# A change to a kernel

A Trainium2 kernel in raw Bass. Each change is traced through the code before it is run; then its result is given, and at the end why.

## The inputs

From the reference program:

~~~python
D_MODEL = 2048
BATCH = 1
SEQ = 512
DEPTH = 1
DEC_BATCH = 1
DEC_SEQ = 64
PAST_LEN = 1024
CHUNK = 64
N_HEADS = D_MODEL // 256
HEAD_DIM = 128
D_ATTN = N_HEADS * HEAD_DIM
D_CONV = D_MODEL // 2
CONV_WIDTH = 31
Q_BLOCK = 128
EPS = 1e-6
D_IN = 4 * D_ATTN + N_HEADS + 3 * D_CONV + 2 * D_MODEL
kernel_name = "fox_conformer_gated_hybrid_stream_step"
_drawn_inputs = setup_inputs
def setup_inputs(seed: int = 0) -> dict:
    key = jax.random.key(seed)
    ks = jax.random.split(key, 24)
    n = jax.random.normal
    D = D_MODEL
    return {
        "x_prompt": n(ks[0], (BATCH, SEQ, D), jnp.float32),
        "x_sample": n(ks[1], (DEC_BATCH, DEC_SEQ, D), jnp.float32),
        "c_prompt": n(ks[2], (BATCH, D), jnp.float32),
        "c_sample": n(ks[3], (DEC_BATCH, D), jnp.float32),
        "cache_k": n(ks[4], (DEPTH, DEC_BATCH, PAST_LEN, N_HEADS, HEAD_DIM), jnp.float32),
        "cache_v": n(ks[5], (DEPTH, DEC_BATCH, PAST_LEN, N_HEADS, HEAD_DIM), jnp.float32),
        "cache_logf": jax.nn.log_sigmoid(3.0 + 0.5 * n(ks[6], (DEPTH, DEC_BATCH, PAST_LEN, N_HEADS), jnp.float32)),
        "state_conv": 0.5 * n(ks[7], (DEPTH, DEC_BATCH, CONV_WIDTH - 1, D_CONV), jnp.float32),
        "w_ada": 0.3 * D ** -0.5 * n(ks[8], (DEPTH, D, 3 * D), jnp.float32),
        "b_ada": 0.02 * n(ks[9], (DEPTH, 3 * D), jnp.float32),
        "norm_g": 1.0 + 0.05 * n(ks[10], (DEPTH, D), jnp.float32),
        "w_in": D ** -0.5 * n(ks[11], (DEPTH, D, D_IN), jnp.float32),
        "b_f": 3.0 + 0.5 * n(ks[12], (DEPTH, N_HEADS), jnp.float32),
        "q_norm_g": 1.0 + 0.05 * n(ks[13], (DEPTH, HEAD_DIM), jnp.float32),
        "k_norm_g": 1.0 + 0.05 * n(ks[14], (DEPTH, HEAD_DIM), jnp.float32),
        "conv_w": CONV_WIDTH ** -0.5 * n(ks[15], (DEPTH, CONV_WIDTH, D_CONV), jnp.float32),
        "conv_b": 0.02 * n(ks[16], (DEPTH, D_CONV), jnp.float32),
        "conv_ln_g": 1.0 + 0.05 * n(ks[17], (DEPTH, D_CONV), jnp.float32),
        "conv_ln_b": 0.02 * n(ks[18], (DEPTH, D_CONV), jnp.float32),
        "w_oa": D_ATTN ** -0.5 * n(ks[19], (DEPTH, D_ATTN, D), jnp.float32),
        "w_ob": D_CONV ** -0.5 * n(ks[20], (DEPTH, D_CONV, D), jnp.float32),
        "w_out": D ** -0.5 * n(ks[21], (DEPTH, D, D), jnp.float32),
    }
def setup_inputs(seed=0):
    import zlib
    import numpy as np
    out = dict(_drawn_inputs(seed))
    spreads = {}
    factors = {'cache_k': 8.0,
     'cache_v': 8.0,
     'cache_logf': 8.0,
     'state_conv': 3.671,
     'q_norm_g': 8.0,
     'conv_b': 8.0,
     'conv_ln_g': 27.187,
     'conv_ln_b': 64.0}
    for name, (base, spread) in spreads.items():
        noise = np.random.default_rng([zlib.crc32(name.encode()), seed]).standard_normal(out[name].shape)
        drawn = base * np.exp(spread * noise) if base else spread * noise
        out[name] = __import__('jax').numpy.asarray(drawn.astype(out[name].dtype))
    for name, factor in factors.items():
        out[name] = (out[name] * factor).astype(out[name].dtype)
    return out
~~~

## The kernel

This version passes the check below. Parts that the changes do not touch are left out, as marked.

~~~python
from contextlib import ExitStack
import concourse.bass as bass
from concourse import mybir
F32 = mybir.dt.float32
F32R = mybir.dt.float32r
ACT = mybir.ActivationFunctionType
ALU = mybir.AluOpType
AX = mybir.AxisListType
P = 128
D = 2048
KT = D // P
NP = 512
NS = 64
T = NP + NS
HC = T // 2
H = 8
PAST = 1024
CT = PAST // P
QB = NP // P
W = 31
PADW = W - 1
EXT = 2 * PADW + T
ACCW = EXT - PADW
S_ST = PADW + NP
S_U = S_ST + PADW
EPS = 1e-6
SCALE = float(P) ** -0.5
MASKED = -1e30
G_PAST = NP
G_NEW = NP + PAST
GW = NP + PAST + NS
UK = 8
UW = UK * P
FIRST, FIRST_DMA = 1, 16
RING = 4
LEAD = 3
AHEAD = 7
AK = 4
AW = 2 * P
A_TILES = 8
A_STEPS = 2 * A_TILES
EARLY = 2
EW = EARLY * P + H
N_PRE = 4
M_PRE = EARLY + N_PRE // 2
B_TURNS = (2 * KT - H - M_PRE) // 2
N_ADA = RING * KT
N_A = H * A_STEPS
N_B = 4 * B_TURNS
N_C = 2 * KT
D_STEPS = 8
N_D = D_STEPS * KT // 2
PRE0 = N_ADA
# ... lines 54 to 57 left out
N_UNITS = D0 + N_D
CENTRE_TURN = 2
LN_TURN = CENTRE_TURN + H // 2
assert B_TURNS == LN_TURN + H // 2
X, Y, Z, V = 4, 5, 6, 7
def build(nc, a, o):
    ctx = ExitStack()
    with ctx:
        top = [((nc.sbuf_base + 63) // 64) * 64]
        def room(nbytes):
            at = top[0]
            top[0] += (nbytes + 31) // 32 * 32
            return at
        def place(name, shape, at, dt=F32):
            return nc.alloc_sbuf_tensor_at(name, shape, dt, offset=at)
        def sb(name, shape, dt=F32):
            n = 4
            for s in shape[1:]:
                n *= s
            return place(name, shape, room(n), dt)
        TB = T * 4
# ... lines 79 to 81 left out
        ones = sb("ones", [P, P])
        ident = sb("ident", [P, P])
        upto = sb("upto", [P, P])
        after = sb("after", [P, P])
        causal = sb("causal", [P, P])
        eps_c = sb("eps_c", [P, 1])
# ... lines 88 to 99 left out
        b_f = sb("b_f", [P, 5, H])
        z_f = sb("z_f", [P, 5, H])
        e_f = sb("e_f", [P, 5, H])
        logf = sb("logf", [P, 5, H])
# ... lines 104 to 114 left out
        h_hi = place("h_hi", [P, KT, T], h_hi_at, F32R)
        h_lo = place("h_lo", [P, KT, T], h_lo_at, F32R)
        x_t = place("x_t", [P, KT, T], x_at)
# ... lines 118 to 123 left out
        sq_x = place("sq_x", [P, 4, T], s_at)
        rstd_x = place("rstd_x", [P, T], s_at + 4 * TB)
# ... lines 126 to 130 left out
        f_rows = place("f_rows", [H, T], early_at + 4 * KT * EW + 8 * (EW + P))
# ... lines 132 to 169 left out
        ps = ctx.enter_context(nc.psum_tensor("ps", [P, 8, 512], F32))
        g_dram = nc.dram_tensor("g_scratch", [H, GW], F32, kind="Internal").ap()
        gb_dram = nc.dram_tensor("silu_gb_scratch", [H, P, T], F32, kind="Internal").ap()
        m_dram = nc.dram_tensor("sigmoid_m_scratch", [2 * KT, P, T], F32, kind="Internal").ap()
        def sem(name):
            return ctx.enter_context(nc.semaphore(name))
        const_in = sem("const_in")
        x_landed = [sem(f"x_landed{g}") for g in range(4)]
        masks_ready = sem("masks_ready")
        pool_step = sem("pool_step")
        zeroed = sem("zeroed")
        w_landed = [sem(f"w_landed{r}") for r in range(RING)]
        hi_ready, lo_ready, w_used = sem("hi_ready"), sem("lo_ready"), sem("w_used")
        tile_evac = sem("tile_evac")
        silu_c = sem("silu_c")
        sqx_ready, sqx_used = sem("sqx_ready"), sem("sqx_used")
        rstdx_ready, rinv_ready = sem("rstdx_ready"), sem("rinv_ready")
        xn_ready = sem("xn_ready")
        mod_ready = sem("mod_ready")
# ... lines 189 to 192 left out
        early_landed, early_hi_ready, early_lo_ready, early_used = (sem(n) for n in ("early_landed", "early_hi_ready", "early_lo_ready", "early_used"))
        f_rows_ready, f_turned, pre_evac = sem("f_rows_ready"), sem("f_turned"), sem("pre_evac")
        gp_done = sem("gp_done")
        f_done, f_act, logf_ready, logf_stored = sem("f_done"), sem("f_act"), sem("logf_ready"), sem("logf_stored")
        g_done, g_rows_ready, g_stored, g_landed = sem("g_done"), sem("g_rows_ready"), sem("g_stored"), sem("g_landed")
# ... lines 198 to 220 left out
        chain = sem("dve_step")
        def banks(b):
            return ps[:, b:b + 2, 0:HC]
        def halves(ap):
            return ap.rearrange("p (c n) -> p c n", c=2)
        def uses(q):
            return 16 * (q + 1)
        def start(engine, semaphores, first):
            for s in semaphores:
                engine.sem_inc(s, first)
        block = ctx.enter_context(nc.Block())
        @block.sync
        def _(sp):
            start(sp, (k_stored, v_stored, c_stored, gb_stored, cw_landed, *y_stored), FIRST_DMA)
            for dst, src in ((c_in, a["c"]), (b_ada, a["b_ada"]), (norm_g, a["norm_g"]), (qk_g, a["qk_g"]),
                             (ln_gb, a["ln_gb"]), (b_f, a["b_f"]), (logf_past, a["logf_past"])):
                sp.dma_start(dst[:], src).then_inc(const_in, 16)
            def load_unit(n, slot):
                sp.dma_start(w_raw[:, slot], a["w"][n]).then_inc(w_landed[slot], 16)
            for g in range(4):
                sp.dma_start(x_t[:, 4 * g:4 * g + 4], a["x"][:, 4 * g:4 * g + 4]).then_inc(x_landed[g], 16)
            for n in range(RING):
                load_unit(n, n)
            sp.dma_start(w_early[:], a["w_early"]).then_inc(early_landed, 16)
            for n in range(RING, AHEAD):
                sp.wait_ge(lo_ready, n - RING + 1)
                load_unit(n, n % RING)
            with sp.Fori(0, KT) as g:
                for u in range(4):
                    sp.wait_ge(lo_ready, 4 * g + u + AHEAD - RING + 1)
                    load_unit(4 * g + u + AHEAD, (u + AHEAD) % RING)
            def store_pre(k):
                sp.wait_ge(pre_evac, k + 1)
                sp.dma_start(m_dram[H + k], s_m[:]).then_inc(m_stored, 16)
            for u in range(N_PRE):
                sp.wait_ge(lo_ready, PRE0 + u + AHEAD - RING + 1)
                load_unit(PRE0 + u + AHEAD, (u + AHEAD) % RING)
                if u == 1:
                    sp.wait_ge(logf_ready, 1)
                    sp.dma_start(o["logf_p"], logf[:, 0:QB]).then_inc(logf_stored, 16)
                    sp.dma_start(o["logf_s"], logf[NS:P, QB]).then_inc(logf_stored, 16)
                if u >= 1:
                    store_pre(u - 1)
            sp.wait_ge(g_rows_ready, 4)
            sp.dma_start(g_dram, g_rows[:]).then_inc(g_stored, 16)
            sp.wait_ge(g_stored, 16)
            store_pre(M_PRE - 1)
            with sp.Fori(0, H) as i:
                for u in range(A_STEPS):
                    sp.wait_ge(lo_ready, A0 + A_STEPS * i + u + AHEAD - RING + 1)
                    load_unit(A0 + A_STEPS * i + u + AHEAD, (u + AHEAD) % RING)
                    if u == 0:
# ... lines 273 to 299 left out
            def b_turn(t):
                for u in range(4):
                    sp.wait_ge(lo_ready, B0 + 4 * t + u + AHEAD - RING + 1)
                    load_unit(B0 + 4 * t + u + AHEAD, (u + AHEAD) % RING)
                    if u % 2:
                        sp.wait_ge(tile_evac, FIRST + 8 * H + 2 * t + u // 2 + 2)
                        sp.dma_start(m_dram[2 * t + H + M_PRE + u // 2], s_m[:]).then_inc(m_stored, 16)
# ... lines 307 to 324 left out
            def x_ahead(t):
                for r in range(2):
                    sp.wait_ge(y_ready, FIRST + 6 * t)
                    sp.dma_start(x_in[:, r], a["xt"][2 * t + r]).then_inc(xin_landed[r], 16)
            def store_y(t):
                for r in range(2):
                    sp.wait_ge(y_ready, FIRST + 6 * t + 3 * r + 3)
                    sp.dma_start(o["y"][2 * t + r], y_out[:, r]).then_inc(y_stored[r], 16)
# ... lines 333 to 346 left out
        def _(pool):
# ... lines 348 to 363 left out
            def normalised(k):
                pool.tensor_tensor(x_t[:, k], x_t[:, k], rstd_x[:], ALU.mult).then_inc(xn_ready, 1)
            def low_parts(k):
                pool.wait_ge(h_hi_ready, k + 1)
                pool.tensor_tensor(h_lo[:, k], x_t[:, k], h_hi[:, k].bitcast(F32), ALU.subtract).then_inc(h_lo_ready, 1)
                pool.wait_ge(early_hi_ready, k + 1)
                pool.tensor_tensor(early_lo[:, 0:EW], w_early[:, k], early_hi[:, 0:EW].bitcast(F32), ALU.subtract).then_inc(early_lo_ready, 1)
# ... lines 371 to 377 left out
            with pool.Fori(0, H + 1) as i:
                pool.wait_ge(conv_done, 2 * (i + 1))
                pool.wait_ge(summed, FIRST + i)
                pool.tensor_tensor(ch_sum[:], ch_sum[:], cv[:, i], ALU.add).then_inc(summed, 1)
            pool.wait_ge(centred, 1)
            pool.memset(sq_sum[:], 0.0).then_inc(sq_summed, 1)
            with pool.Fori(0, H) as i:
                pool.wait_ge(sqb_ready, i + 1)
                pool.wait_ge(sq_summed, i + 1)
                pool.tensor_tensor(sq_sum[:], sq_sum[:], sq_b[:], ALU.add).then_inc(sq_summed, 1)
        @block.scalar
        def _(act):
            start(act, (sc_evac, tile_evac, pv_evac, qkn_ready), FIRST)
            act.wait_ge(const_in, 16 * 7)
            act.activation(c_silu[:], c_in[:], ACT.Silu).then_inc(silu_c, 1)
            act.wait_ge(zeroed, 1)
            act.wait_ge(silu_c, 1)
            c_hi = c_parts[:, 0:4 * KT].rearrange("p (k r) -> p k r", r=4)[:, :, 0:2]
            act.activation(c_hi, c_silu[:], ACT.Copy).then_inc(silu_c, 1)
            for k in range(KT):
                if k % 4 == 0:
                    act.wait_ge(x_landed[k // 4], 16)
                if k >= 4:
                    act.wait_ge(sqx_used, k - 3)
                act.activation(sq_x[:, k % 4], x_t[:, k], ACT.Square).then_inc(sqx_ready, 1)
            def hi(slot, use, prior=None):
                act.wait_ge(w_landed[slot], use)
                if prior is not None:
                    act.wait_ge(w_used, prior)
                act.activation(w_hi[:, slot], w_raw[:, slot], ACT.Copy).then_inc(hi_ready, 1)
            for n in range(LEAD):
                hi(n, uses(0))
            act.wait_ge(sqx_used, KT)
            act.wait_ge(masks_ready, 1)
            act.activation(halves(rstd_x[:]), banks(X), ACT.Sqrt, scale=1.0 / D, bias=eps_c[:]).then_inc(rstdx_ready, 1)
            act.wait_ge(early_landed, 16)
            act.wait_ge(zeroed, 3)
            def ada_group(g, first=False, k=None):
                for u in range(4):
                    if u == 3:
                        act.wait_ge(w_used, 4 * g + 4)
                        act.activation(ada_rows[:], ps[0:4, 0, 0:AW], ACT.Copy).then_inc(rows_ready, 1)
                    hi((u + LEAD) % RING, uses(g + (u + LEAD) // RING), 4 * g + u if not (first and u == 0) else None)
                    if k is not None and u == 0:
                        h_high(k)
                    if k is not None and u == 1:
                        early_high(k)
            def h_high(k):
                act.wait_ge(h_ready, 2 * k + 2)
                act.activation(h_hi[:, k], x_t[:, k], ACT.Copy).then_inc(h_hi_ready, 1)
            def early_high(k, first=False):
                if not first:
                    act.wait_ge(early_used, k)
                act.activation(early_hi[:, 0:EW], w_early[:, k], ACT.Copy).then_inc(early_hi_ready, 1)
            ada_group(0, first=True)
            early_high(0, first=True)
            ada_group(1)
            ada_group(2)
            h_high(0)
            with act.Fori(3, KT) as g:
                ada_group(g, k=g - 2)
            for k in range(KT - 2, KT):
                h_high(k)
                early_high(k)
            def pre_hi(u):
                hi((u + LEAD) % RING, uses((PRE0 + u + LEAD) // RING), PRE0 + u)
            def pre_out(k, bank):
                if k:
                    act.wait_ge(m_stored, 16 * k)
                act.activation(halves(s_m[:]), banks(bank), ACT.Sigmoid).then_inc(pre_evac, 1)
            act.wait_ge(f_done, 1)
            act.activation(halves(f_rows[:]), ps[0:H, 2:4, 0:HC], ACT.Copy).then_inc(f_rows_ready, 1)
            pre_hi(0)
            act.wait_ge(tile_evac, FIRST + 1)
            act.activation(e_f[:], z_f[:], ACT.Abs).then_inc(f_act, 1)
            act.wait_ge(f_act, 1)
            act.activation(e_f[:], e_f[:], ACT.Exp, scale=-1.0).then_inc(f_act, 1)
            act.wait_ge(f_act, 2)
            act.activation(e_f[:], e_f[:], ACT.Ln, bias=ones[:, 0:1]).then_inc(f_act, 1)
            pre_hi(1)
            act.wait_ge(early_used, KT)
            pre_out(0, 4)
            pre_hi(2)
            pre_out(1, 6)
            pre_out(2, 2)
            pre_hi(3)
            act.wait_ge(w_used, PRE0 + N_PRE)
            pre_out(3, 4)
            act.wait_ge(g_stored, 16)
            with act.Fori(0, H) as i:
                def evac(t, dst, func):
                    return act.activation(dst, banks(2 * (t % 2)), func)
                def norm_root(n, bank):
                    act.wait_ge(ss_done, 2 * i + n + 1)
                    act.wait_ge(qkn_ready, FIRST + 2 * i + n)
                    act.activation(halves(rs[:]), banks(bank), ACT.Sqrt, scale=1.0 / P, bias=eps_c[:]).then_inc(std_ready, 1)
                def exp(j):
                    act.wait_ge(prep_done, 5 * i + j + 1)
                    s = s_p[:, j % 2, 0:P * (j + 1)] if j < QB else s_s[0:NS]
                    m = P if j < QB else NS
                    act.activation(s, s, ACT.Exp, bias=stat_neg[0:m, j:j + 1], accum_out=stat_sum[0:m, j:j + 1]).then_inc(exp_done, 1)
                def probs_t(j):
                    act.wait_ge(tr_done, 5 * i + j + 1)
                    act.activation(p_t[:, 0:j + 1].rearrange("p j q -> p (j q)"), ps[:, Z, 0:P * (j + 1)], ACT.Copy).then_inc(pt_ready, 1)
                for u in range(A_STEPS):
                    hi((u + LEAD) % RING, uses(A0 // 4 + 4 * i + (u + LEAD) // RING), A0 + A_STEPS * i + u)
                    if u == 2:
                        evac(0, halves(qn[:]), ACT.Copy).then_inc(tile_evac, 1)
                        act.wait_ge(tile_evac, FIRST + 8 * i + 2)
                        act.activation(sq[:], qn[:], ACT.Square).then_inc(sq_ready, 1)
                    if u == 3:
# ... lines 489 to 536 left out
            def b_turn(t, work=lambda r: None):
                for r in range(2):
                    for u in (2 * r, 2 * r + 1):
                        hi((u + LEAD) % RING, uses(B0 // 4 + t + (u + LEAD) // RING), B0 + 4 * t + u)
                    work(r)
                    act.wait_ge(w_used, B0 + 4 * t + 2 * r + 2)
                    act.wait_ge(m_stored, 16 * (H + M_PRE + 2 * t + r))
                    act.activation(halves(s_m[:]), banks(2 * r), ACT.Sigmoid).then_inc(tile_evac, 1)
# ... lines 545 to 552 left out
                def squares(r):
                    c = 2 * (t - CENTRE_TURN) + r
                    act.activation(ya_hi[:, c], y_a[:, c], ACT.Copy).then_inc(ya_hi_ready, 1)
                    act.wait_ge(centred, c + 2)
                    act.wait_ge(sq_summed, c + 1)
                    act.activation(sq_b[:], cv[:, c + 1], ACT.Square).then_inc(sqb_ready, 1)
# ... lines 559 to 562 left out
                def silus(r):
                    c = 2 * (t - LN_TURN) + r
                    act.wait_ge(scaled, c + 1)
                    act.activation(cv[:, c + 1], cv[:, c + 1], ACT.Silu, scale=ln_cur[:, 0:1], bias=ln_cur[:, 1:2]).then_inc(ln_silu, 1)
# ... lines 567 to 576 left out
            def gate_rows(t):
                act.wait_ge(w_used, D0 + D_STEPS * t + 5)
                act.activation(ada_rows[:], ps[0:4, X, 0:AW], ACT.Copy).then_inc(rows_ready, 1)
# ... lines 580 to 589 left out
        def _(dve):
            start(dve, (yb_ready, merged, y_ready, mg_lo_ready, u_ready), FIRST)
            base, turn, per, k = [0], [None], [0], [0]
            def step(ins):
                ins.then_inc(chain, 1)
                k[0] += 1
                dve.wait_ge(chain, base[0] + k[0] if turn[0] is None else turn[0] * per[0] + base[0] + k[0])
            def enter(i, n):
                base[0], k[0] = base[0] + k[0], 0
                turn[0], per[0] = i, n
            def leave(turns, first=0):
                assert k[0] == per[0], (k[0], per[0])
                base[0], k[0], turn[0] = base[0] + turns * per[0], 0, None
            dve.memset(c_parts[:].bitcast(F32), 0.0).then_inc(zeroed, 1)
            dve.memset(early_hi[:].bitcast(F32), 0.0).then_inc(zeroed, 1)
            dve.memset(early_lo[:].bitcast(F32), 0.0).then_inc(zeroed, 1)
            dve.wait_ge(masks_ready, 1)
            dve.tensor_tensor(pick[:], ident[0:4, 0:2], ident[0:4, 2:4], ALU.add).then_inc(pick_ready, 1)
            dve.wait_ge(silu_c, 2)
            c_part = c_parts[:, 0:4 * KT].rearrange("p (k r) -> p k r", r=4)
            dve.tensor_tensor(c_part[:, :, 2:4], c_silu[:], c_part[:, :, 0:2].bitcast(F32), ALU.subtract).then_inc(parts_ready, 1)
            def lo(ready, slot):
                dve.wait_ge(hi_ready, ready)
                dve.tensor_tensor(w_lo[:, slot], w_raw[:, slot], w_hi[:, slot].bitcast(F32), ALU.subtract).then_inc(lo_ready, 1)
            for n in range(LEAD):
                lo(n + 1, n)
            dve.wait_ge(rstdx_ready, 1)
            dve.reciprocal(rstd_x[:], rstd_x[:]).then_inc(rinv_ready, 1)
            dve.wait_ge(gp_done, 1)
            for bank, at in ((6, G_PAST), (7, G_PAST + 512)):
                dve.tensor_copy(g_rows[:, at:at + 512], ps[0:H, bank, :]).then_inc(g_rows_ready, 1)
            def h_tile(k):
                m = 2 * k
                dve.wait_ge(cols_done, k + 1)
                dve.tensor_scalar(mod[:, m], ps[:, 1, 0:2], b_ada[:, bass.ds(m, 1)], None, ALU.add).then_inc(mod_ready, 1)
                step(dve.tensor_scalar(mod[:, m + 1], ps[:, 1, 2:4], b_ada[:, bass.ds(m + 1, 1)], 1.0, ALU.add, ALU.add))
                dve.tensor_scalar(mod[:, m + 1], mod[:, m + 1], norm_g[:, bass.ds(k, 1)], None, ALU.mult).then_inc(mod_ready, 1)
                dve.wait_ge(mod_ready, m + 2)
                dve.wait_ge(xn_ready, k + 1)
                for lo_, hi_, s in ((0, NP, 0), (NP, T, 1)):
                    dve.tensor_scalar(x_t[:, k, lo_:hi_], x_t[:, k, lo_:hi_], mod[:, m + 1, s:s + 1],
                                      mod[:, m, s:s + 1], ALU.mult, ALU.add).then_inc(h_ready, 1)
            def ada_los(g, work=False):
                for u in range(4):
                    lo(4 * g + u + LEAD + 1, (u + LEAD) % RING)
                    if work and u == 2:
                        h_tile(g - 1)
            ada_los(0)
            with dve.Fori(1, KT) as g:
                enter(g - 1, 1)
                ada_los(g, True)
                leave(KT - 1)
            h_tile(KT - 1)
            def pre_lo(u):
                lo(PRE0 + u + LEAD + 1, (u + LEAD) % RING)
            pre_lo(0)
            dve.wait_ge(f_turned, 1)
            dve.tensor_tensor(z_f[:], ps[:, 1, 0:5 * H].rearrange("p (t h) -> p t h", h=H), b_f[:], ALU.add).then_inc(tile_evac, 1)
            dve.wait_ge(f_act, 3)
            dve.scalar_tensor_tensor(out=logf[:], in0=z_f[:], scalar=0.0, in1=e_f[:], op0=ALU.min, op1=ALU.subtract).then_inc(logf_ready, 1)
            pre_lo(1)
            dve.wait_ge(g_done, 1)
            for bank, at, n in ((0, 0, NP), (1, G_NEW, NS)):
                dve.tensor_scalar(g_rows[:, at:at + n], ps[0:H, bank, 0:n], -1.0, None, ALU.mult).then_inc(g_rows_ready, 1)
            pre_lo(2)
            pre_lo(3)
            dve.wait_ge(g_stored, 16)
            def conv_step(taps, out):
                for w in taps:
                    if w == 0:
                        step(dve.tensor_scalar(acc[:], ext[:, 0:ACCW], conv_w[:, 0:1], conv_w[:, W:W + 1], ALU.mult, ALU.add))
                    elif w < W - 1:
                        step(dve.scalar_tensor_tensor(out=acc[:], in0=ext[:, w:w + ACCW], scalar=conv_w[:, w:w + 1],
                                                      in1=acc[:], op0=ALU.mult, op1=ALU.add))
                    else:
                        for a0, n, c0 in ((0, NP, 0), (S_ST, NS, NP)):
                            dve.scalar_tensor_tensor(out=out[:, c0:c0 + n], in0=ext[:, w + a0:w + a0 + n],
                                                     scalar=conv_w[:, w:w + 1], in1=acc[:, a0:a0 + n],
                                                     op0=ALU.mult, op1=ALU.add).then_inc(conv_done, 1)
            CONV = [range(0, 4)] + [range(4 + 3 * j, 7 + 3 * j) for j in range(9)]
            CONV_STEPS = W - 1
            dve.memset(ext[:], 0.0).then_inc(zeroed, 1)
            dve.memset(conv_w[:], 0.0).then_inc(zeroed, 1)
            dve.memset(s_s[NS:P, 0:P], 0.0).then_inc(zeroed, 1)
            dve.wait_ge(zeroed, 6)
            with dve.Fori(0, H) as i:
                enter(i, CONV_STEPS + 2 + 2 * 5)
                def normed(n, dst):
                    dve.wait_ge(std_ready, 2 * i + n + 1)
                    step(dve.reciprocal(rs[:], rs[:]))
                    dve.scalar_tensor_tensor(out=dst[:], in0=dst[:], scalar=qk_g[:, n:n + 1], in1=rs[:],
                                             op0=ALU.mult, op1=ALU.mult).then_inc(qkn_ready, 1)
                def scores_in(n, dst, bank, bias):
                    dve.wait_ge(sc_done, 7 * i + n + 1)
                    m, w = dst.shape[0], dst.shape[1]
                    dve.scalar_tensor_tensor(out=dst, in0=ps[0:m, bank, 0:w], scalar=SCALE, in1=g_b[0:m, bias:bias + w],
                                             op0=ALU.mult, op1=ALU.add).then_inc(sc_evac, 1)
                def prepare(j, n, s, last, m):
                    dve.wait_ge(sc_evac, FIRST + 7 * i + n + 1)
                    step(dve.tensor_tensor(s[:, last:last + m], s[:, last:last + m], causal[0:m, 0:m], ALU.add))
                    step(dve.tensor_reduce(stat_max[0:m, j:j + 1], s[:, 0:last + m], AX.X, ALU.max))
                    dve.tensor_scalar(stat_neg[0:m, j:j + 1], stat_max[0:m, j:j + 1], -1.0, None, ALU.mult).then_inc(prep_done, 1)
                def normalise(j, s, m):
                    dve.wait_ge(exp_done, 5 * i + j + 1)
                    dve.reciprocal(stat_inv[0:m, j:j + 1], stat_sum[0:m, j:j + 1]).then_inc(inv_done, 1)
                    dve.wait_ge(inv_done, 5 * i + j + 1)
                    dve.tensor_scalar(s, s, stat_inv[0:m, j:j + 1], None, ALU.mult).then_inc(p_ready, 1)
                def attended(j):
                    dve.wait_ge(pv_done, FIRST + 5 * i + j + 1)
                    n = P if j < QB else NS
                    y = y_a[:, i, P * j:P * j + n]
                    dve.tensor_tensor(y, y, ps[:, V, 0:n], ALU.mult).then_inc(pv_evac, 1)
# ... lines 702 to 738 left out
            def b_los(t, work=lambda r: None):
                for r in range(2):
                    for u in (2 * r, 2 * r + 1):
                        lo(B0 + 4 * t + u + LEAD + 1, (u + LEAD) % RING)
                    work(r)
# ... lines 744 to 756 left out
                def centre(r):
                    c = 2 * (t - CENTRE_TURN) + r
                    dve.tensor_tensor(cv[:, c + 1], cv[:, c + 1], mu[:], ALU.subtract).then_inc(centred, 1)
                    dve.wait_ge(ya_hi_ready, c + 1)
                    dve.tensor_tensor(ya_lo[:, c], y_a[:, c], ya_hi[:, c].bitcast(F32), ALU.subtract).then_inc(ya_lo_ready, 1)
# ... lines 762 to 765 left out
                def scale_c(r):
                    c = 2 * (t - LN_TURN) + r
                    dve.tensor_copy(ln_cur[:], ln_gb[:, c]).then_inc(lncur_ready, 1)
                    dve.wait_ge(lncur_ready, c + 1)
                    dve.tensor_tensor(cv[:, c + 1], cv[:, c + 1], rstd[:], ALU.mult).then_inc(scaled, 1)
                    dve.wait_ge(ln_silu, c + 1)
                    dve.wait_ge(gb_landed[r], 16 * (t - LN_TURN + 1))
                    dve.tensor_tensor(cv[:, c + 1], cv[:, c + 1], gb_in[:, r], ALU.mult).then_inc(yb_ready, 1)
# ... lines 774 to 794 left out
            def out_tile(t, r):
                j = 2 * t + r
                dve.wait_ge(w_used, D0 + D_STEPS * t + 2 * r + 6)
                dve.wait_ge(xin_landed[r], 16 * (t + 1))
                dve.wait_ge(y_stored[r], FIRST_DMA + 16 * t)
                for bank, lo_, hi_, at, s in ((0, 0, HC, 0, 0), (1, 0, NP - HC, HC, 0), (1, NP - HC, HC, NP, 1)):
                    n = hi_ - lo_
                    dve.scalar_tensor_tensor(out=y_out[:, r, at:at + n], in0=ps[:, 2 * r + bank, lo_:hi_],
                                             scalar=gate[:, j, s:s + 1], in1=x_in[:, r, at:at + n],
                                             op0=ALU.mult, op1=ALU.add).then_inc(y_ready, 1)
            def gate_cols(t):
                dve.wait_ge(cols_done, KT + t + 1)
                for r in range(2):
                    j = 2 * t + r
                    dve.tensor_scalar(gate[:, j], ps[:, Z, 2 * r:2 * r + 2], b_ada[:, bass.ds(j + 2 * KT, 1)], None,
                                      ALU.add).then_inc(gate_ready, 1)
                dve.wait_ge(gate_ready, 2 * t + 2)
            with dve.Fori(0, KT // 2 - 1) as t:
# ... lines 813 to 824 left out
        def _(pe):
            start(pe, (pv_done,), FIRST)
            pe.wait_ge(masks_ready, 4)
            pe.wait_ge(const_in, 16 * 7)
            for tt in range(CT):
                for t2 in range(tt, CT):
                    mm = pe.matmul(ps[0:H, 6 + tt // 4, P * (tt % 4):P * (tt % 4 + 1)], logf_past[:, t2], ones[:] if t2 > tt else after[:],
                                   start=(t2 == tt), stop=(t2 == CT - 1))
            mm.then_inc(gp_done, 1)
            for k in range(KT):
                pe.wait_ge(sqx_ready, k + 1)
                for c in range(2):
                    mm = pe.matmul(ps[:, X + c, 0:HC], ones[:], sq_x[:, k % 4, c * HC:(c + 1) * HC], start=(k == 0), stop=(k == KT - 1))
                mm.then_inc(sqx_used, 1)
            def columns(slot, ready, k0, bank, start, stop):
                pe.wait_ge(hi_ready, ready)
                pe.wait_ge(lo_ready, ready)
                for kk in range(AK):
                    cs = c_parts[:, 4 * (k0 + kk):4 * (k0 + kk) + P]
                    for n, w in enumerate((w_hi, w_lo)):
                        mm = pe.matmul(ps[:, bank, 0:AW], cs, w[:, slot, AW * kk:AW * (kk + 1)],
                                       start=(start and kk == 0 and n == 0), stop=(stop and kk == AK - 1 and n == 1))
                mm.then_inc(w_used, 1)
            def to_columns(group, bank, read):
                pe.wait_ge(rows_ready, group + 1)
                if read is not None:
                    pe.wait_ge(*read)
                for m in range(2):
                    mm = pe.matmul(ps[:, bank, 2 * m:2 * m + 2], ada_rows[:, P * m:P * (m + 1)], pick[:], start=True, stop=True)
                mm.then_inc(cols_done, 1)
            def three(out, w, kk, parts, start, stop):
                (whi, wlo), (xhi, xlo) = w, parts
                n = 0
                for wp, xp in ((whi, xhi), (whi, xlo), (wlo, xhi)):
                    for c in range(2):
                        mm = pe.matmul(out[:, c], wp[:, kk * P:(kk + 1) * P], xp[:, c * HC:(c + 1) * HC],
                                       start=(start and n == 0), stop=(stop and n == 2))
                    n += 1
                return mm
            def unit(ready, slot, bank, src, k0, start, stop):
                pe.wait_ge(hi_ready, ready)
                pe.wait_ge(lo_ready, ready)
                for kk in range(UK):
                    mm = three(banks(bank), (w_hi[:, slot], w_lo[:, slot]), kk, (src[0][:, k0 + kk], src[1][:, k0 + kk]),
                               start and kk == 0, stop and kk == UK - 1)
                mm.then_inc(w_used, 1)
            def early_products(k, first=False, last=False):
                pe.wait_ge(h_lo_ready, k + 1)
                pe.wait_ge(early_lo_ready, k + 1)
                for n, at in enumerate((EARLY * P, 0, P)):
                    for m, (wp, xp) in enumerate(((early_hi, h_hi), (early_hi, h_lo), (early_lo, h_hi))):
                        for c in range(2):
                            mm = pe.matmul(ps[:, 2 + 2 * n + c, 0:HC], wp[:, at:at + P], xp[:, k, c * HC:(c + 1) * HC],
                                           start=(first and m == 0), stop=(last and m == 2))
                    if last and n == 0:
                        mm.then_inc(f_done, 1)
                mm.then_inc(early_used, 1)
            pe.wait_ge(parts_ready, 1)
            pe.wait_ge(pick_ready, 1)
            pe.wait_ge(g_rows_ready, 2)
            def ada_group(g, turned=True, k=None, first=False, second_on=True):
                if turned:
                    pe.wait_ge(rows_ready, g)
                for u in range(4):
                    columns(u, 4 * g + u + 1, AK * u, 0, u == 0, u == 3)
                    if u == 1 and turned:
                        to_columns(g - 1, 1, (mod_ready, 2 * g - 2) if second_on else None)
                if k is not None:
                    early_products(k, first)
            ada_group(0, turned=False)
            ada_group(1, second_on=False)
            ada_group(2, k=0, first=True)
            with pe.Fori(3, KT) as g:
                ada_group(g, k=g - 2)
            to_columns(KT - 1, 1, (mod_ready, 2 * KT - 2))
            early_products(KT - 2)
            early_products(KT - 1, last=True)
            pe.wait_ge(f_rows_ready, 1)
            for tt in range(5):
                at = P * tt if tt < QB else T - P
                mm = pe.transpose(ps[:, 1, H * tt:H * (tt + 1)], f_rows[:, at:at + P], ident[0:H, 0:H])
            mm.then_inc(f_turned, 1)
            unit(PRE0 + 1, 0, 2, (h_hi, h_lo), 0, True, False)
            pe.wait_ge(logf_ready, 1)
            for tt in range(QB):
                for t2 in range(tt + 1):
                    pe.matmul(ps[0:H, 0, P * tt:P * (tt + 1)], logf[:, t2], ones[:] if t2 < tt else upto[:], start=(t2 == 0), stop=(t2 == tt))
            pe.matmul(ps[0:H, 1, 0:NS], logf[NS:P, QB], upto[NS:P, NS:P], start=True, stop=True).then_inc(g_done, 1)
            unit(PRE0 + 2, 1, 2, (h_hi, h_lo), UK, False, True)
            pe.wait_ge(pre_evac, 1)
            unit(PRE0 + 3, 2, 4, (h_hi, h_lo), 0, True, False)
            unit(PRE0 + 4, 3, 4, (h_hi, h_lo), UK, False, True)
            pe.wait_ge(g_rows_ready, 4)
            pe.wait_ge(pre_evac, 3)
            h_parts = (h_hi, h_lo)
            with pe.Fori(0, H) as i:
                def square_sum(n, bank):
                    pe.wait_ge(sq_ready, 2 * i + n + 1)
                    for c in range(2):
                        mm = pe.matmul(ps[:, bank + c, 0:HC], ones[:], sq[:, c * HC:(c + 1) * HC], start=True, stop=True)
                    mm.then_inc(ss_done, 1)
                def scores(n, bank, q, keys, evacuated):
                    pe.wait_ge(sc_evac, FIRST + 7 * i + evacuated)
                    pe.matmul(ps[0:q.shape[1], bank, 0:keys.shape[1]], q, keys, start=True, stop=True).then_inc(sc_done, 1)
                def prompt_scores(b):
                    scores(b, X + b % 2, qn[:, P * b:P * (b + 1)], kn[:, 0:P * (b + 1)], max(b - 1, 0))
                def turn_probs(b):
                    pe.wait_ge(p_ready, 5 * i + b + 1)
                    if b:
                        pe.wait_ge(pt_ready, 6 * i + b)
                    for j in range(b + 1):
                        mm = pe.transpose(ps[:, Z, P * j:P * (j + 1)], s_p[:, b % 2, P * j:P * (j + 1)], ident[:])
                    mm.then_inc(tr_done, 1)
                def values(b):
                    pe.wait_ge(pt_ready, 6 * i + b + 1)
                    pe.wait_ge(pv_evac, FIRST + 5 * i + b)
                    for j in range(b + 1):
                        mm = pe.matmul(ps[:, V, 0:P], v_tok[:, j], p_t[:, j], start=(j == 0), stop=(j == b))
                    mm.then_inc(pv_done, 1)
# ... lines 944 to 995 left out
            def b_turn(t):
                for u in range(4):
                    if u % 2 == 0:
                        pe.wait_ge(tile_evac, FIRST + 8 * H + 2 * t + u // 2)
                    unit(B0 + 4 * t + u + 1, u, 2 * (u // 2), h_parts, UK * (u % 2), u % 2 == 0, u % 2 == 1)
            def column_sum(src, done):
                for c in range(2):
                    mm = pe.matmul(ps[:, X + c, 0:HC], ones[:], src[:, c * HC:(c + 1) * HC], start=True, stop=True)
                mm.then_inc(done, 1)
# ... lines 1005 to 1017 left out
            def merge_turn(t, first=False):
                for r in range(2):
                    if not first:
                        pe.wait_ge(merged, FIRST + 2 * t + r - 1)
                    unit(C0 + 4 * t + 2 * r + 1, 2 * r, 4 * r, (ya_hi, ya_lo), 0, True, True)
                    if first and r == 0:
                        pe.wait_ge(tile_evac, FIRST + 8 * H + 2 * B_TURNS + 1)
                    if first:
                        pe.wait_ge(yb_lo_ready, H)
                    unit(C0 + 4 * t + 2 * r + 2, 2 * r + 1, 4 * r + 2, (yb_hi, yb_lo), 0, True, True)
# ... lines 1028 to 1031 left out
                def part(u, r, half):
                    if half == 0 and not first:
                        pe.wait_ge(y_ready, FIRST + 6 * t + 3 * r - 3)
                    unit(D0 + D_STEPS * t + u + 1, u % RING, 2 * r, (mg_hi, mg_lo), UK * half, half == 0, half == 1)
                def gate_part(u, k):
                    columns(u % RING, D0 + D_STEPS * t + u + 1, AK * k, X, k == 0, k == 3)
# ... lines 1038 to 1054 left out
def kernel(**inp):
# ... lines 1056 to 1058 left out
    def cols(v):
        return v.reshape(-1, P).T
    def units(w):
        kk, nn = w.shape
        return w.reshape(kk // (P * UK), UK, P, nn // P, P).transpose(3, 0, 2, 1, 4).reshape(-1, P, UW)
# ... lines 1064 to 1072 left out
    DA = H * P
    parts, at = {}, 0
# ... lines 1075 to 1108 left out
    for name, v in arrays.items():
        feed[f"in_{name}"] = np.ascontiguousarray(v)
        a[name] = nc.dram_tensor(f"in_{name}", v.shape, F32, kind="ExternalInput").ap()
    for name, shape in outs.items():
        o[name] = nc.dram_tensor(f"out_{name}", shape, F32, kind="ExternalOutput").ap()
# ... lines 1114 to 1126 left out
~~~

## The check

Each version is built for the chip and then run in the instruction-level simulator with its race detector on. The run must end, and the outputs must be finite and agree with the reference within bounds. A version can fail by a data race, a semaphore race, a deadlock, NaN or inf, wrong values, a read of memory that it has not written, or a refusal by the build. The simulator fills memory that was never written with NaN and refuses most reads of bytes that still belong to an earlier tile.

## Change 1, to the kernel above

~~~diff
--- before.py
+++ after.py
@@ -237,14 +237,14 @@
                 sp.dma_start(dst[:], src).then_inc(const_in, 16)
             def load_unit(n, slot):
                 sp.dma_start(w_raw[:, slot], a["w"][n]).then_inc(w_landed[slot], 16)
+            for n in range(RING):
+                load_unit(n, n)
             for g in range(4):
                 sp.dma_start(x_t[:, 4 * g:4 * g + 4], a["x"][:, 4 * g:4 * g + 4]).then_inc(x_landed[g], 16)
-            for n in range(RING):
-                load_unit(n, n)
+                if RING + g < AHEAD:
+                    sp.wait_ge(lo_ready, g + 1)
+                    load_unit(RING + g, g)
             sp.dma_start(w_early[:], a["w_early"]).then_inc(early_landed, 16)
-            for n in range(RING, AHEAD):
-                sp.wait_ge(lo_ready, n - RING + 1)
-                load_unit(n, n % RING)
             with sp.Fori(0, KT) as g:
                 for u in range(4):
                     sp.wait_ge(lo_ready, 4 * g + u + AHEAD - RING + 1)
@@ -394,12 +394,12 @@
             act.wait_ge(silu_c, 1)
             c_hi = c_parts[:, 0:4 * KT].rearrange("p (k r) -> p k r", r=4)[:, :, 0:2]
             act.activation(c_hi, c_silu[:], ACT.Copy).then_inc(silu_c, 1)
-            for k in range(KT):
-                if k % 4 == 0:
-                    act.wait_ge(x_landed[k // 4], 16)
-                if k >= 4:
-                    act.wait_ge(sqx_used, k - 3)
-                act.activation(sq_x[:, k % 4], x_t[:, k], ACT.Square).then_inc(sqx_ready, 1)
+            def squares_of_x(g):
+                act.wait_ge(x_landed[g], 16)
+                for k in range(4 * g, 4 * g + 4):
+                    if k >= 4:
+                        act.wait_ge(sqx_used, k - 3)
+                    act.activation(sq_x[:, k % 4], x_t[:, k], ACT.Square).then_inc(sqx_ready, 1)
             def hi(slot, use, prior=None):
                 act.wait_ge(w_landed[slot], use)
                 if prior is not None:
@@ -407,12 +407,12 @@
                 act.activation(w_hi[:, slot], w_raw[:, slot], ACT.Copy).then_inc(hi_ready, 1)
             for n in range(LEAD):
                 hi(n, uses(0))
-            act.wait_ge(sqx_used, KT)
-            act.wait_ge(masks_ready, 1)
-            act.activation(halves(rstd_x[:]), banks(X), ACT.Sqrt, scale=1.0 / D, bias=eps_c[:]).then_inc(rstdx_ready, 1)
-            act.wait_ge(early_landed, 16)
-            act.wait_ge(zeroed, 3)
-            def ada_group(g, first=False, k=None):
+            def root_of_x(u):
+                if u == 0:
+                    act.wait_ge(sqx_used, KT)
+                    act.wait_ge(masks_ready, 1)
+                    act.activation(halves(rstd_x[:]), banks(X), ACT.Sqrt, scale=1.0 / D, bias=eps_c[:]).then_inc(rstdx_ready, 1)
+            def ada_group(g, first=False, k=None, work=lambda u: None):
                 for u in range(4):
                     if u == 3:
                         act.wait_ge(w_used, 4 * g + 4)
@@ -422,6 +422,7 @@
                         h_high(k)
                     if k is not None and u == 1:
                         early_high(k)
+                    work(u)
             def h_high(k):
                 act.wait_ge(h_ready, 2 * k + 2)
                 act.activation(h_hi[:, k], x_t[:, k], ACT.Copy).then_inc(h_hi_ready, 1)
@@ -429,9 +430,11 @@
                 if not first:
                     act.wait_ge(early_used, k)
                 act.activation(early_hi[:, 0:EW], w_early[:, k], ACT.Copy).then_inc(early_hi_ready, 1)
-            ada_group(0, first=True)
+            ada_group(0, first=True, work=squares_of_x)
+            ada_group(1, work=root_of_x)
+            act.wait_ge(early_landed, 16)
+            act.wait_ge(zeroed, 3)
             early_high(0, first=True)
-            ada_group(1)
             ada_group(2)
             h_high(0)
             with act.Fori(3, KT) as g:
@@ -445,9 +448,9 @@
                 if k:
                     act.wait_ge(m_stored, 16 * k)
                 act.activation(halves(s_m[:]), banks(bank), ACT.Sigmoid).then_inc(pre_evac, 1)
+            pre_hi(0)
             act.wait_ge(f_done, 1)
             act.activation(halves(f_rows[:]), ps[0:H, 2:4, 0:HC], ACT.Copy).then_inc(f_rows_ready, 1)
-            pre_hi(0)
             act.wait_ge(tile_evac, FIRST + 1)
             act.activation(e_f[:], z_f[:], ACT.Abs).then_inc(f_act, 1)
             act.wait_ge(f_act, 1)
@@ -459,7 +462,7 @@
             pre_out(0, 4)
             pre_hi(2)
             pre_out(1, 6)
-            pre_out(2, 2)
+            pre_out(2, 0)
             pre_hi(3)
             act.wait_ge(w_used, PRE0 + N_PRE)
             pre_out(3, 4)
@@ -613,43 +616,55 @@
                 dve.tensor_tensor(w_lo[:, slot], w_raw[:, slot], w_hi[:, slot].bitcast(F32), ALU.subtract).then_inc(lo_ready, 1)
             for n in range(LEAD):
                 lo(n + 1, n)
-            dve.wait_ge(rstdx_ready, 1)
-            dve.reciprocal(rstd_x[:], rstd_x[:]).then_inc(rinv_ready, 1)
             dve.wait_ge(gp_done, 1)
             for bank, at in ((6, G_PAST), (7, G_PAST + 512)):
                 dve.tensor_copy(g_rows[:, at:at + 512], ps[0:H, bank, :]).then_inc(g_rows_ready, 1)
-            def h_tile(k):
+            def mod_cols(k):
                 m = 2 * k
                 dve.wait_ge(cols_done, k + 1)
                 dve.tensor_scalar(mod[:, m], ps[:, 1, 0:2], b_ada[:, bass.ds(m, 1)], None, ALU.add).then_inc(mod_ready, 1)
                 step(dve.tensor_scalar(mod[:, m + 1], ps[:, 1, 2:4], b_ada[:, bass.ds(m + 1, 1)], 1.0, ALU.add, ALU.add))
                 dve.tensor_scalar(mod[:, m + 1], mod[:, m + 1], norm_g[:, bass.ds(k, 1)], None, ALU.mult).then_inc(mod_ready, 1)
+            def modulate(k):
+                m = 2 * k
                 dve.wait_ge(mod_ready, m + 2)
                 dve.wait_ge(xn_ready, k + 1)
                 for lo_, hi_, s in ((0, NP, 0), (NP, T, 1)):
                     dve.tensor_scalar(x_t[:, k, lo_:hi_], x_t[:, k, lo_:hi_], mod[:, m + 1, s:s + 1],
                                       mod[:, m, s:s + 1], ALU.mult, ALU.add).then_inc(h_ready, 1)
-            def ada_los(g, work=False):
+            def ada_los(g, work=lambda u: None):
                 for u in range(4):
                     lo(4 * g + u + LEAD + 1, (u + LEAD) % RING)
-                    if work and u == 2:
-                        h_tile(g - 1)
+                    work(u)
+            def inverse_root(u):
+                if u == 0:
+                    dve.wait_ge(rstdx_ready, 1)
+                    dve.reciprocal(rstd_x[:], rstd_x[:]).then_inc(rinv_ready, 1)
+                if u == 2:
+                    mod_cols(0)
             ada_los(0)
-            with dve.Fori(1, KT) as g:
-                enter(g - 1, 1)
-                ada_los(g, True)
-                leave(KT - 1)
-            h_tile(KT - 1)
+            ada_los(1, inverse_root)
+            modulate(0)
+            with dve.Fori(2, KT) as g:
+                def h_tile(u):
+                    if u == 2:
+                        mod_cols(g - 1)
+                        modulate(g - 1)
+                enter(g - 2, 1)
+                ada_los(g, h_tile)
+                leave(KT - 2)
+            mod_cols(KT - 1)
+            modulate(KT - 1)
             def pre_lo(u):
                 lo(PRE0 + u + LEAD + 1, (u + LEAD) % RING)
             pre_lo(0)
             dve.wait_ge(f_turned, 1)
-            dve.tensor_tensor(z_f[:], ps[:, 1, 0:5 * H].rearrange("p (t h) -> p t h", h=H), b_f[:], ALU.add).then_inc(tile_evac, 1)
+            dve.tensor_tensor(z_f[:], ps[:, 2, 0:5 * H].rearrange("p (t h) -> p t h", h=H), b_f[:], ALU.add).then_inc(tile_evac, 1)
             dve.wait_ge(f_act, 3)
             dve.scalar_tensor_tensor(out=logf[:], in0=z_f[:], scalar=0.0, in1=e_f[:], op0=ALU.min, op1=ALU.subtract).then_inc(logf_ready, 1)
             pre_lo(1)
             dve.wait_ge(g_done, 1)
-            for bank, at, n in ((0, 0, NP), (1, G_NEW, NS)):
+            for bank, at, n in ((2, 0, NP), (3, G_NEW, NS)):
                 dve.tensor_scalar(g_rows[:, at:at + n], ps[0:H, bank, 0:n], -1.0, None, ALU.mult).then_inc(g_rows_ready, 1)
             pre_lo(2)
             pre_lo(3)
@@ -831,11 +846,12 @@
                     mm = pe.matmul(ps[0:H, 6 + tt // 4, P * (tt % 4):P * (tt % 4 + 1)], logf_past[:, t2], ones[:] if t2 > tt else after[:],
                                    start=(t2 == tt), stop=(t2 == CT - 1))
             mm.then_inc(gp_done, 1)
-            for k in range(KT):
-                pe.wait_ge(sqx_ready, k + 1)
-                for c in range(2):
-                    mm = pe.matmul(ps[:, X + c, 0:HC], ones[:], sq_x[:, k % 4, c * HC:(c + 1) * HC], start=(k == 0), stop=(k == KT - 1))
-                mm.then_inc(sqx_used, 1)
+            def sums_of_x(g):
+                for k in range(4 * g, 4 * g + 4):
+                    pe.wait_ge(sqx_ready, k + 1)
+                    for c in range(2):
+                        mm = pe.matmul(ps[:, X + c, 0:HC], ones[:], sq_x[:, k % 4, c * HC:(c + 1) * HC], start=(k == 0), stop=(k == KT - 1))
+                    mm.then_inc(sqx_used, 1)
             def columns(slot, ready, k0, bank, start, stop):
                 pe.wait_ge(hi_ready, ready)
                 pe.wait_ge(lo_ready, ready)
@@ -881,38 +897,42 @@
                 mm.then_inc(early_used, 1)
             pe.wait_ge(parts_ready, 1)
             pe.wait_ge(pick_ready, 1)
-            pe.wait_ge(g_rows_ready, 2)
-            def ada_group(g, turned=True, k=None, first=False, second_on=True):
+            def ada_group(g, turned=True, k=None, first=False, second_on=True, work=lambda u: None):
                 if turned:
                     pe.wait_ge(rows_ready, g)
                 for u in range(4):
                     columns(u, 4 * g + u + 1, AK * u, 0, u == 0, u == 3)
                     if u == 1 and turned:
                         to_columns(g - 1, 1, (mod_ready, 2 * g - 2) if second_on else None)
+                    work(u)
                 if k is not None:
                     early_products(k, first)
             ada_group(0, turned=False)
-            ada_group(1, second_on=False)
+            sums_of_x(0)
+            sums_of_x(1)
+            ada_group(1, second_on=False, work=lambda u: sums_of_x(u + 2) if u < 2 else None)
+            pe.wait_ge(g_rows_ready, 2)
             ada_group(2, k=0, first=True)
             with pe.Fori(3, KT) as g:
                 ada_group(g, k=g - 2)
             to_columns(KT - 1, 1, (mod_ready, 2 * KT - 2))
+            pe.wait_ge(mod_ready, 2 * KT)
+            unit(PRE0 + 1, 0, 0, (h_hi, h_lo), 0, True, False)
             early_products(KT - 2)
             early_products(KT - 1, last=True)
+            unit(PRE0 + 2, 1, 0, (h_hi, h_lo), UK, False, True)
             pe.wait_ge(f_rows_ready, 1)
             for tt in range(5):
                 at = P * tt if tt < QB else T - P
-                mm = pe.transpose(ps[:, 1, H * tt:H * (tt + 1)], f_rows[:, at:at + P], ident[0:H, 0:H])
+                mm = pe.transpose(ps[:, 2, H * tt:H * (tt + 1)], f_rows[:, at:at + P], ident[0:H, 0:H])
             mm.then_inc(f_turned, 1)
-            unit(PRE0 + 1, 0, 2, (h_hi, h_lo), 0, True, False)
+            pe.wait_ge(pre_evac, 1)
+            unit(PRE0 + 3, 2, 4, (h_hi, h_lo), 0, True, False)
             pe.wait_ge(logf_ready, 1)
             for tt in range(QB):
                 for t2 in range(tt + 1):
-                    pe.matmul(ps[0:H, 0, P * tt:P * (tt + 1)], logf[:, t2], ones[:] if t2 < tt else upto[:], start=(t2 == 0), stop=(t2 == tt))
-            pe.matmul(ps[0:H, 1, 0:NS], logf[NS:P, QB], upto[NS:P, NS:P], start=True, stop=True).then_inc(g_done, 1)
-            unit(PRE0 + 2, 1, 2, (h_hi, h_lo), UK, False, True)
-            pe.wait_ge(pre_evac, 1)
-            unit(PRE0 + 3, 2, 4, (h_hi, h_lo), 0, True, False)
+                    pe.matmul(ps[0:H, 2, P * tt:P * (tt + 1)], logf[:, t2], ones[:] if t2 < tt else upto[:], start=(t2 == 0), stop=(t2 == tt))
+            pe.matmul(ps[0:H, 3, 0:NS], logf[NS:P, QB], upto[NS:P, NS:P], start=True, stop=True).then_inc(g_done, 1)
             unit(PRE0 + 4, 3, 4, (h_hi, h_lo), UK, False, True)
             pe.wait_ge(g_rows_ready, 4)
             pe.wait_ge(pre_evac, 3)
~~~

### Trace

1. The diff, hunk by hunk.
 - SP: units 0..3 load first. The four x loads then interleave with units 4..6 behind `lo_ready` 1..3, and `w_early` comes last.
 - ACT: the squares become `squares_of_x(g)`, the root becomes `root_of_x`, and both run inside `ada_group(0)` and `ada_group(1)`. The `early_landed` and `zeroed` waits move below group 1. `pre_hi(0)` goes ahead of the `f_done` wait. `pre_out(2, 0)` replaces bank 2.
 - DVE: the reciprocal moves into `ada_los(1)`, so the `g_rows` copies run earlier. `h_tile` splits into `mod_cols` and `modulate`, and the loop starts at 2. `z_f` is read from bank 2, the g rows from banks 2 and 3.
 - PE: `sums_of_x` is spread over groups 0 and 1, and the `g_rows_ready` 2 wait moves before group 2. The first two pre units use bank 0 around the last early products. Transposes go to bank 2, g sums to banks 2 and 3.

2. SP start. Can it block? `sp.wait_ge(lo_ready, g + 1)` at g=0 needs `lo(1, 0)`, which needs `hi(0, uses(0))`. ACT reaches that after the const loads and the silu, with no x wait in front now. Unit 0 is issued before any of these waits. Unit 4 overwrites `w_raw` slot 0 only after lo 1, and lo 1 follows hi 1. Units 5 and 6 follow lo 2 and 3. g=3 loads no unit. The Fori begins with unit 7 behind `lo_ready` 4, as before.

3. Group 0, ACT against PE. Both removed loops had run before any column product; can the interleave cycle?
 - ACT u=0: hi n=3 without prior, then squares k=0..3 behind `x_landed[0]`.
 - PE: columns 1..4 need hi and lo 1..4. lo 4 comes from `ada_los(0)` u=0, after the `gp_done` wait that PE meets earlier. PE then has w_used=4 and runs `sums_of_x(0)`, giving sqx_used=4.
 - ACT u=1: hi n=4 with w_used>=1, unit 4 landed (w_landed[0]=32), squares k=4..7 needing sqx_used 1..4. PE's `sums_of_x(1)` takes it to 8.
 - ACT u=2: hi n=5, squares 8..11 needing 5..8. They need no more of PE.
 - ACT u=3: w_used>=4, rows copied (rows_ready=1), hi n=6, then squares 12..15 needing sqx_used 9..12.

4. Group 1. PE waits rows_ready 1, which ACT gives before squares 12. `columns` ready 5 needs hi 5 and lo 5, both reachable. `sums_of_x(2)` gives 9..12, which frees ACT. `columns` ready 6, `to_columns(0, 1, None)`, then `sums_of_x(3)` gives 16. ACT's `ada_group(1)` u=0 does hi n=7, then waits sqx_used 16 and takes the root. DVE does lo 8 before waiting `rstdx_ready`. No engine waits on something behind it. The `sq_x` slot k%4 is rewritten only after `sqx_used` k-3, so its earlier square was consumed.

5. Do open accumulations collide? `sums_of_x` holds banks 4 and 5, `columns` holds bank 0, `to_columns` bank 1, the past sums banks 6 and 7. The Trainium skill puts the zero region of a first matmul within its own 2 KiB bank, so one group does not clear another. `early_products(0)` later writes banks 2..7: banks 6 and 7 are guarded by the moved `pe.wait_ge(g_rows_ready, 2)`. Banks 4 and 5 are guarded through h_lo, h_hi, h_ready, xn and rinv back to the root.

6. Early weights. `early_high(0)` still follows `early_landed` and `zeroed` 3, and no earlier printed ACT line touches `early_hi`. Its first consumer, Pool, waits `early_hi_ready`.

7. DVE chain count. `mod_cols(0)` is outside a loop: base 0, k=1, wait chain 1. `enter(g - 2, 1)` sets base 1, so g=2 waits 0+1+1=2, g=9 waits 9, g=15 waits 15. `leave(KT - 2)` asserts 1==1 and sets base to 1+14=15; `mod_cols(15)` waits 16. That makes 16 steps, the old total, so later chain bases hold.

8. Late modulation of tile 0: does ACT stall? `modulate(0)` runs after lo 11, which needs hi 11, ACT's group 1 u=3. `h_high(0)` comes after ACT's group 2. `h_high(1)` at g=3 needs `modulate(1)` in `ada_los(2)` u=2, which needs cols_done 2 from PE group 2. That needs nothing from `h_high`. Bank 1 is rewritten by `to_columns(1)` only after mod_ready 2, so both reads are done.

9. End of ada. Unit 65 writes banks 0 and 1. Bank 0's last reader is the `ada_rows` copy, covered by rows_ready 16 in `to_columns(15)`. Bank 1's reader is `mod_cols(15)`, covered by `pe.wait_ge(mod_ready, 2 * KT)` = 32, incremented after the chained step. Its hi and lo 65 come from group 15 u=1. It reads h tiles 0..7, whose low parts PE has already waited for. Unit 66 needs hi and lo 66 and tiles 8..15, covered by `early_products(15)`'s h_lo_ready 16. Its start is False onto bank 0, and no other matmul hits banks 0 and 1 between.

10. Why does `pre_hi(0)` move? It needs w_used 64 and unit 67 landed, both available, and it no longer waits for f. DVE's `pre_lo(0)` gets hi 68. ACT reads banks 2 and 3 into `f_rows` after `f_done` while PE writes 4..7 and then 0 and 1: distinct banks. The transposes into bank 2 follow f_rows_ready. DVE's `z_f` read follows f_turned, from the same bank 2.

11. Pre_evac 1 on PE now comes before the g sums; a cycle? ACT's `pre_out(0, 4)` needs `tile_evac`, from DVE's `z_f`, from f_turned, already issued; then f_act, `pre_hi(1)` with w_used 65, and early_used 16. `k=0` has no store wait. So it is met. Unit 67 overwrites banks 4 and 5 after that. The g sums wait logf_ready, which follows the `z_f` read of bank 2; bank 3's reader was the f_rows copy. DVE reads banks 2 and 3 after g_done.

12. Stores. `pre_hi(2)` waits w_used 66, which also covers the data for `pre_out(2, 0)`. `pre_out(1, 6)` needs store 0, which SP issues at u=1 after lo 69 and logf; lo 69 precedes DVE's g_done wait. `pre_out(2, 0)` needs store 1 at SP u=2 after lo 70, after g_done, which PE reaches without further ACT help. `pre_hi(3)` gives hi 71, lo 71, store 2, `pre_out(3, 4)`. The order of m tiles is unchanged.

13. Entry to A. `evac` puts t=0 in banks 0 and 1, t=1 in 2 and 3. Banks 0 and 1 are now free at pre_evac 3, and 2 and 3 at g_rows_ready 4: the roles swap and both waits remain. Part of this loop is left out.

14. One moved write: `g_rows` is copied before the root instead of after. Its placement is left out, so whether it shares bytes with `sq_x` cannot be read. The printed lines show no sharing. `mod`, `rstd_x` and `x_t` keep their ordering: Pool's scaling of `x_t` follows `rinv_ready` in name, though that wait line is left out.

15. Weighing. Counts, banks and waits all close on printed lines. The riskiest new access is unit 65 on bank 1 beside DVE's column read, closed by `pe.wait_ge(mod_ready, 2 * KT)`. The remaining doubt is the unseen layout of `g_rows`. A pass is expected.

Verdict before the run: it passes the check (chance of passing: 85 in 100).

### Result

The version passed the check.

## Why change 1 passed

A near version deadlocked:

~~~text
DeadlockException: Deadlock detected!
simulate(): machine quiescent with 21 timeline(s) still parked — deadlock:
  core 0 I-1743: parked on SemWait { wait: SyncWait { sync_type: semaphore, id: 112, ant_name: Some("hi_ready"), wait_mode: sem_ge_imm, wait_value: Some(7), wait_reg: None }, receive_overhead_ns: 7 }
  core 0 I-2842: parked on SemWait { wait: SyncWait { sync_type: semaphore, id: 124, ant_name: Some("rows_ready"), wait_mode: sem_ge_imm, wait_value: Some(1), wait_reg: None }, receive_overhead_ns: 12 }
[cut]
~~~

From that version to this one:

~~~diff
--- before.py
+++ after.py
@@ -910,5 +910,6 @@
             ada_group(0, turned=False)
             sums_of_x(0)
-            ada_group(1, second_on=False, work=lambda u: sums_of_x(u + 1) if u < 3 else None)
+            sums_of_x(1)
+            ada_group(1, second_on=False, work=lambda u: sums_of_x(u + 2) if u < 2 else None)
             pe.wait_ge(g_rows_ready, 2)
             ada_group(2, k=0, first=True)
~~~

The riskiest place is the loop between ACT and PE in ada group 0. ACT's `squares_of_x(2)` waits `sqx_used` at `k - 3`, which is 5 for k=8. It runs at u=2, before the u=3 `ada_rows` copy that raises `rows_ready` to 1. PE's group 1 opens with `pe.wait_ge(rows_ready, g)`, g=1. So PE must raise `sqx_used` to 8 before that wait, and the unconditional `sums_of_x(1)` after `sums_of_x(0)` does it. Squares 12..15 need 9..12, which `sums_of_x(2)` gives after `rows_ready` 1. By then ACT has made the copy.

The near version called `sums_of_x(u + 1)` inside group 1, behind that wait. `sqx_used` stopped at 4, ACT likely parked at the wait for 5 (its line is cut), and `rows_ready` stayed 0.

The message fits. `rows_ready` 1 is likely PE's wait. `hi_ready` 7 is likely DVE's `lo(7, ...)`: ACT makes the seventh hi only at u=3, after the copy.

The rule comes from the code: each engine runs its stream in order, so a wait cannot be met by an increment placed after a wait that depends on it. That the later bank moves hold on a chip is not run.

The trace in hindsight. Step 3 decided it: it counted squares 8..11 needing `sqx_used` 5..8 and gave them `sums_of_x(1)`, "They need no more of PE". That is the dependence the near version broke, though step 3 did not say that the call must precede the `rows_ready` wait; step 4 only adds that the copy comes before squares 12.



Steps 5 and 14 rest partly on left-out Pool lines and on the placement of `g_rows`, and step 13 on a partly left-out loop. The pass settles those doubts for the simulator only.

To carry over. When a loop is spread over two engines' streams in place of a block that ran first, list for each slice the count its partner needs, and check that the partner's increments precede any wait that only this engine's later lines can meet.
